# A change to a kernel

A Trainium2 kernel in Tile for eight cores. Each change is traced through the code before it is run; then its result is given, and at the end why.

## The inputs

From the reference program:

~~~python
D_MODEL = 1024
BATCH = 1
SEQ = 128
DEPTH = 2
DEC_BATCH = 1
DEC_SEQ = 1024
PAST_LEN = 256
GRID_W = 64
N_MIXERS = 2
N_HYENA = (DEPTH + 1) // 2
N_MLA = DEPTH // 2
EPS = 1e-6
HY_WIDTH = D_MODEL
SHORT_CONV = 3
FILTER_BANDS = 16
FILTER_EMB = 1 + 2 * FILTER_BANDS
FILTER_HIDDEN = 64
FAST_DECAY_PCT = 0.3
SLOW_DECAY_PCT = 1.5
DECAY_TARGET = 1e-2
N_HEADS = 16
Q_LORA = 384
KV_LORA = 256
QK_NOPE = 64
QK_ROPE = 32
V_HEAD = 64
ROPE_THETA = 10000.0
Q_BLOCK = 128
MLA_IN = Q_LORA + KV_LORA + QK_ROPE + N_HEADS * V_HEAD
kernel_name = 'hybrid_hyena_mla_diffusion_step'
_drawn_inputs = setup_float32
def setup_float32(seed: int = 0) -> dict:
    key = jax.random.key(0)
    ks = iter(jax.random.split(key, 40))
    f32 = jnp.float32
    def nrm(shape, s=1.0):
        return jax.random.normal(next(ks), shape, f32) * s
    D = D_MODEL
    return {
        'x_prompt': nrm((BATCH, SEQ, D)),
        'x_sample': nrm((DEC_BATCH, DEC_SEQ, D)),
        'cache_ckv': nrm((DEC_BATCH, N_MLA, PAST_LEN, KV_LORA)),
        'cache_kpe': nrm((DEC_BATCH, N_MLA, PAST_LEN, QK_ROPE)),
        'c': nrm((DEC_BATCH, D)),
        'c_ctx': nrm((D,)),
        'norm_w': 1.0 + nrm((DEPTH, D), 0.02),
        'ada_w': nrm((DEPTH, D, 3 * D), 0.5 * D ** -0.5),
        'ada_b': nrm((DEPTH, 3 * D), 0.02),
        'hy_w_in': nrm((N_HYENA, D, 4 * HY_WIDTH), D ** -0.5),
        'hy_conv_w': nrm((N_HYENA, SHORT_CONV, 3 * HY_WIDTH), 0.5),
        'hy_conv_b': nrm((N_HYENA, 3 * HY_WIDTH), 0.02),
        'hy_f_w1': nrm((N_HYENA, FILTER_EMB, FILTER_HIDDEN), FILTER_EMB ** -0.5),
        'hy_f_b1': nrm((N_HYENA, FILTER_HIDDEN), 0.02),
        'hy_f_freq': 1.0 + nrm((N_HYENA, FILTER_HIDDEN), 0.1),
        'hy_f_w2': nrm((N_HYENA, FILTER_HIDDEN, FILTER_HIDDEN), FILTER_HIDDEN ** -0.5),
        'hy_f_b2': nrm((N_HYENA, FILTER_HIDDEN), 0.02),
        'hy_f_w3': nrm((N_HYENA, FILTER_HIDDEN, 2 * HY_WIDTH), FILTER_HIDDEN ** -0.5),
        'hy_f_bias': nrm((N_HYENA, HY_WIDTH), 0.1),
        'hy_w_out': nrm((N_HYENA, HY_WIDTH, D), HY_WIDTH ** -0.5),
        'mla_w_in': nrm((N_MLA, D, MLA_IN), D ** -0.5),
        'mla_q_norm': 1.0 + nrm((N_MLA, Q_LORA), 0.02),
        'mla_w_qb': nrm((N_MLA, Q_LORA, N_HEADS * (QK_NOPE + QK_ROPE)), Q_LORA ** -0.5),
        'mla_kv_norm': 1.0 + nrm((N_MLA, KV_LORA), 0.02),
        'mla_w_kvb': nrm((N_MLA, KV_LORA, N_HEADS * (QK_NOPE + V_HEAD)), KV_LORA ** -0.5),
        'mla_w_o': nrm((N_MLA, N_HEADS * V_HEAD, D), (N_HEADS * V_HEAD) ** -0.5),
        'final_norm': 1.0 + nrm((D,), 0.02),
    }
def setup_float32(seed=0):
    import zlib
    import numpy as np
    out = dict(_drawn_inputs(seed))
    spreads = {}
    factors = {'cache_ckv': 8.0,
     'cache_kpe': 8.0,
     'norm_w': 2.977,
     'hy_conv_b': 8.0,
     'hy_f_b1': 8.0,
     'hy_f_freq': 8.0,
     'hy_f_b2': 8.0,
     'hy_f_bias': 3.347,
     'mla_q_norm': 8.0,
     'mla_kv_norm': 7.321,
     'final_norm': 7.588}
    for name, (base, spread) in spreads.items():
        noise = np.random.default_rng([zlib.crc32(name.encode()), seed]).standard_normal(out[name].shape)
        drawn = base * np.exp(spread * noise) if base else spread * noise
        out[name] = __import__('jax').numpy.asarray(drawn.astype(out[name].dtype))
    for name, factor in factors.items():
        out[name] = (out[name] * factor).astype(out[name].dtype)
    return out
def setup_inputs():
    return {k: jnp.asarray(v).astype(jnp.bfloat16) for k, v in setup_float32(0).items()}
~~~

## The kernel

This version passes the check below. Parts that the changes do not touch are left out, as marked.

~~~python
import math
import ml_dtypes
import numpy as np
import concourse.bass as bass
from concourse import mybir
from concourse.kernels.custom_comms.operand import get_peer_info
from concourse.libnrt import PhysicalAddress, logical_to_physical_core_id
from concourse.kernels.custom_comms.mesh import tile_mesh_allgather_device, tile_mesh_alltoall_device
AF = mybir.ActivationFunctionType
ALU = mybir.AluOpType
AX = mybir.AxisListType
BF = mybir.dt.bfloat16
H = mybir.dt.float16
F32 = mybir.dt.float32
G8 = [list(range(8))]
EPS = 1e-6
bf16 = ml_dtypes.bfloat16
def input_shard_spec():
    m = ("core_a", "core_b", "hbm")
    return {
        "ada_w": (None, None, m),
        "ada_b": (None, m),
        "hy_f_bias": (None, m),
        "mla_w_qb": (None, None, m),
        "mla_w_kvb": (None, None, m),
    }
def _consts():
# ... lines 28 to 33 left out
    TF = np.stack([np.cos(ang(t, ke)), np.sin(ang(t, kse)), np.cos(ang(t, ko)), np.sin(ang(t, ko))])
    wce = np.where(m == 0, 1.0, 2.0) / 2048.0
    wo = np.full(512, 2.0 / 2048.0)
    TI = np.stack([(TF[0] * wce).T, (TF[1] * wce).T, (TF[2] * wo).T, (TF[3] * wo).T])
    an2 = lambda k: np.pi * np.outer(t, k) / 1024.0
    TH = np.stack([np.cos(an2(ke)), np.sin(an2(ke)), np.cos(an2(ko)), np.sin(an2(ko))])
# ... lines 40 to 46 left out
    P = np.stack(
# ... lines 48 to 62 left out
    P = np.concatenate([P, ex[None]])
# ... lines 64 to 66 left out
    def feats(L):
        f32 = np.float32
        tt = np.linspace(0.0, 1.0, L, dtype=f32)[:, None]
        w = (f32(2.0 * math.pi / L) * np.arange(L, dtype=f32))[:, None]
        bands = np.linspace(1e-4, 15, 16, dtype=f32)[None, :]
        z = np.concatenate([tt, np.cos(bands * w), -np.sin(bands * w)], axis=-1).astype(np.float32)
        return z.T
# ... lines 74 to 99 left out
def kernel(tc, ins, outs):
    nc = tc.nc
    V, S, T, P = nc.vector, nc.scalar, nc.tensor, nc.gpsimd
    C = {k: nc.inline_tensor(v, name="cst" + k) for k, v in _consts().items()}
# ... lines 104 to 108 left out
    with tc.sbuf_pool(name="main", bufs=1) as sb:
        def tl(shape, dt, name):
            return sb.tile(shape, dt, name=name)
        s1cm = tc.sbuf_pool(name="ph1", bufs=1)
        s1 = s1cm.__enter__()
        adaw = [s1.tile([128, 8, 384], BF, name="adaw%d" % l) for l in range(2)]
        small = tl([38, 128], BF, "small")
        small2 = tl([17, 128], BF, "small2")
        IB = tl([128, 2, 128], BF, "IB")
        PT = tl([128, 9, 128], H, "PT")
        IH = tl([128, 128], H, "IH")
        xrA = s1.tile([128, 4, 1024], BF, name="xrA", tag="xrA")
        xrB = s1.tile([128, 5, 1024], BF, name="xrB", tag="xrB")
        xr = lambda a: xrA[:, a, :] if a < 4 else xrB[:, a - 4, :]
        win = s1.tile([128, 8, 4, 128], BF, name="win")
        zf = s1.tile([99, 1152], BF, name="zf")
        fw1 = s1.tile([99, 64], BF, name="fw1")
        fw2 = s1.tile([64, 64], BF, name="fw2")
        fw3 = s1.tile([64, 2, 128], BF, name="fw3")
        fv3 = s1.tile([3, 64], BF, name="fv3")
        fb = s1.tile([1, 128], BF, name="fb")
        dec = s1.tile([128, 1152], H, name="dec")
        xoA = s1.tile([80, 1024], BF, name="xoA", tag="xoA")
        xoB = s1.tile([64, 1024], BF, name="xoB", tag="xoB")
# ... lines 133 to 138 left out
        wmi = sb.tile([128, 8, 672], BF, name="wmi", tag="wmi")
        def late_loads():
            nc.sync.dma_start(out=xoA[16:80, :], in_=ins["x_sample"][0][c64a, :])
            nc.sync.dma_start(out=xoA[0:16, :], in_=ins["x_prompt"][0][c16, :])
            nc.sync.dma_start(out=xoB[:], in_=ins["x_sample"][0][c64b, :])
            for t_ in range(2):
                nc.sync.dma_start(
                    out=coT[64 + 32 * t_ : 96 + 32 * t_], in_=C["CO"][bass.ds(pid, 1), :, t_, :].rearrange("a p t -> (a p) t")
                )
            nc.sync.dma_start(out=wqb[:], in_=ins["mla_w_qb"][0].rearrange("(k p) n -> p k n", p=128))
            nc.sync.dma_start(out=wkv[:], in_=ins["mla_w_kvb"][0].rearrange("(k p) n -> p k n", p=128))
            nc.sync.dma_start(out=cck[:], in_=ins["cache_ckv"][0, 0].rearrange("(a p) d -> p a d", p=128))
            nc.sync.dma_start(out=ckp[:], in_=ins["cache_kpe"][0, 0].rearrange("(a p) d -> p a d", p=128))
        def tab(nm):
            t_ = s1.tile([128, 4, 4, 512], H, name=nm, tag="tab", bufs=2)
            nc.sync.dma_start(out=t_[:], in_=C[nm][:])
            return t_
        E = mybir.EngineType
# ... lines 157 to 162 left out
        def xload(i):
            nc.sync.dma_start(
                out=(xrA, xrB)[i // 2][:, 2 * (i % 2) : 2 * (i % 2) + 2, :],
                in_=ins["x_sample"][0][256 * i : 256 * i + 256, :].rearrange("(a p) d -> p a d", p=128),
            )
# ... lines 168 to 177 left out
        vecs = tl([128, 55], F32, "vecs")
        vec = lambda key, j=0: vecs[:, rows[key] + j : rows[key] + j + 1]
        epsc = tl([128, 1], F32, "epsc")
        V.memset(epsc[:], EPS)
# ... lines 182 to 186 left out
        x1T = tl([128, 8, 144], H, "x1T")
        mods = tl([128, 2, 2, 24], F32, "mods")
        A = tl([128, 2, 2, 8], F32, "A")
        rcv = tl([128, 8, 144], H, "rcv")
        snd = tl([128, 8, 144], H, "snd")
        xoT = tl([128, 8, 144], BF, "xoT")
        big = tl([128, 4, 8, 144], H, "big")
        with tc.psum_pool(name="ps1", bufs=8) as ps:
            def pb(shape, dt, name):
                return ps.tile(shape, dt, name=name, tag="b")
            pv = pb([128, 38], BF, "pv")
            T.transpose(pv[:], small[:], identb[0:38, 0:38])
            V.tensor_copy(out=vecs[:, 0:38], in_=pv[:])
            sc = tl([128, 8, 2], H, "sc")
            S.activation(
                sc[:].rearrange("p k c -> p c k"), vecs[:, 0:16].rearrange("p (c k) -> p c k", c=2), AF.Silu
            )
            def ada_mine(l):
                pa = pb([128, 3, 2], F32, "pa")
                for b in range(3):
                    for k in range(8):
                        T.matmul(
                            pa[:, b, :], lhsT=adaw[l][:, k, b * 128 : (b + 1) * 128], rhs=sc[:, k, :],
                            start=(k == 0), stop=(k == 7),
                        )
                am = tl([128, 3, 2], F32, "am%d" % l)
                ab = vecs[:, rows["ab"] + 3 * l : rows["ab"] + 3 * l + 3]
                V.tensor_tensor(out=am[:], in0=pa[:], in1=ab.unsqueeze(2).to_broadcast([128, 3, 2]), op=ALU.add)
                return am
            ag = [tl([128, 8, 6], F32, "ag%d" % l) for l in range(2)]
            def ada_gather(l, am):
                tile_mesh_allgather_device(
                    tc, ag[l][:], am[:].rearrange("p b c -> p (b c)"), "R p f -> S p R f", replica_groups=G8
                )
            def ada_mods(l):
                agv = ag[l][:].rearrange("p r (b c) -> p r b c", b=3)
                for cnd in range(2):
                    V.tensor_copy(
                        out=mods[:, l, cnd, :].rearrange("p (r b) -> p r b", b=3), in_=agv[:, :, :, cnd]
                    )
                    V.scalar_tensor_tensor(
                        out=A[:, l, cnd, :], in0=mods[:, l, cnd, 8:16], scalar=1.0,
                        in1=vecs[:, rows["nw"] + 8 * l : rows["nw"] + 8 * l + 8], op0=ALU.add, op1=ALU.mult,
                    )
# ... lines 231 to 233 left out
            hT = s1.tile([128, 8, 1152], H, name="hT", tag="hT")
            fv = tl([64, 8], F32, "fv")
            M = 12582912.0
            hd = s1.tile([64, 1152], F32, name="hd", tag="fA")
            nn = s1.tile([64, 1152], F32, name="nn", tag="fB")
            hq = s1.tile([64, 2, 1152], H, name="hq", tag="fC")
            h2 = s1.tile([64, 1152], H, name="h2")
            hh = s1.tile([128, 2, 1156], H, name="hh")
            hp = s1.tile([128, 2, 2, 512], H, name="hp")
            nrm = tl([128, 6], F32, "nrm")
            xh, pxs = {}, {}
            def sq(a):
                jk = s1.tile([128, 1024], BF, name="jk", bufs=1)
                S.activation(jk[:], xr(a), AF.Square, scale=1.0 / 32, accum_out=ss[:, a : a + 1])
                P.tensor_tensor(out=ss[:, a : a + 1], in0=ss[:, a : a + 1], in1=epsc[:], op=ALU.add)
                P.tensor_tensor(out=rr[:, a : a + 1], in0=ss[:, a : a + 1], in1=mhalf[:], op=ALU.pow)
            def nt(a):
                xh[a] = s1.tile([128, 1024], H, name="xh", bufs=2)
                V.tensor_scalar(xh[a][:], xr(a), rr[:, a : a + 1], None, op0=ALU.mult)
                pxs[a] = pb([128, 8, 128], H, "px")
                for k in range(8):
                    T.transpose(pxs[a][:, k, :], xh[a][:, k * 128 : (k + 1) * 128], ident)
            def ev(a):
                V.tensor_copy(out=hT[:, :, a * 128 : (a + 1) * 128], in_=pxs[a][:])
            pf = {}
            def L1mm(i):
                o, w = zc[i]
                pf[i] = pb([64, 512], F32, "pf")
                T.matmul(pf[i][:, 0:w], lhsT=fw1[:], rhs=zf[:, o : o + w], start=True, stop=True)
            def L2mm(i):
                o, w = zc[i]
                pf[i] = pb([64, 512], F32, "pf")
                T.matmul(pf[i][:, 0:w], lhsT=fw2[:], rhs=hq[:, 0, o : o + w], start=True, stop=False)
                T.matmul(pf[i][:, 0:w], lhsT=fw2[:], rhs=hq[:, 1, o : o + w], start=False, stop=True)
            def La(i, b):
                o, w = zc[i]
                S.activation(hd[:, o : o + w], pf[i][:, 0:w], AF.Identity, scale=fv[:, 3:4], bias=fv[:, b : b + 1])
            def Lv(i):
                o, w = zc[i]
                V.tensor_scalar(nn[:, o : o + w], hd[:, o : o + w], M, -M, op0=ALU.add, op1=ALU.add)
                V.tensor_tensor(out=hd[:, o : o + w], in0=hd[:, o : o + w], in1=nn[:, o : o + w], op=ALU.subtract)
            def L1s(i):
                o, w = zc[i]
                S.activation(nn[:, o : o + w], hd[:, o : o + w], AF.Sin, scale=6.283185)
                S.activation(hq[:, 0, o : o + w], hd[:, o : o + w], AF.Sin, scale=6.283185)
                V.tensor_tensor(
                    out=hq[:, 1, o : o + w], in0=nn[:, o : o + w], in1=hq[:, 0, o : o + w], op=ALU.subtract
                )
            def L2s(i):
                o, w = zc[i]
                S.activation(h2[:, o : o + w], hd[:, o : o + w], AF.Sin, scale=6.283185)
            def hhmm(h, i):
                o, w = zc[i]
                pf["h", h, i] = pb([128, 512], F32, "pf")
                T.matmul(pf["h", h, i][:, 0:w], lhsT=fw3[:, h, :], rhs=h2[:, o : o + w], start=True, stop=True)
            def hhv(h, i):
                o, w = zc[i]
                oo = o if o < 1024 else 1028
                V.tensor_tensor(out=hh[:, h, oo : oo + w], in0=pf["h", h, i][:, 0:w], in1=dec[:, o : o + w], op=ALU.mult)
            def habs(h):
                jk = s1.tile([128, 1024], BF, name="jk", bufs=1)
                S.activation(jk[:], hh[:, h, 0:1024], AF.Abs, accum_out=nrm[:, h : h + 1])
                jk = s1.tile([128, 1024], BF, name="jk", bufs=1)
                S.activation(jk[:, 0:128], hh[:, h, 1028:1156], AF.Abs, accum_out=nrm[:, 2 + h : 3 + h])
            def hfold(h):
                for j, op in enumerate((ALU.add, ALU.subtract)):
                    V.tensor_tensor(out=hp[:, j, h, :], in0=hh[:, h, 0:512], in1=hh[:, h, 1024:512:-1], op=op)
# ... lines 301 to 327 left out
            TH = tab("TH")
# ... lines 329 to 331 left out
            TF = tab("TF")
# ... lines 333 to 337 left out
            wins = s1.tile([128, 8, 4, 128], H, name="wins")
            def mkwins(sl):
                for k in range(8):
                    V.tensor_scalar(wins[:, k, sl, :], win[:, k, sl, :], A[:, 0, 0, k : k + 1], None, op0=ALU.mult)
            bias = tl([128, 4], F32, "bias")
            def mkbias(bs):
                pbi = pb([128, 2], F32, "pbi")
                for i, b in enumerate(bs):
                    for k in range(8):
                        T.matmul(
                            pbi[:, i : i + 1], lhsT=win[:, k, b, :], rhs=shb[:, k : k + 1], start=(k == 0), stop=(k == 7)
                        )
                for i, b in enumerate(bs):
                    V.tensor_copy(out=bias[:, b : b + 1], in_=pbi[:, i : i + 1])
# ... lines 352 to 355 left out
            u = s1.tile([128, 3, 1156], H, name="u", tag="xrA")
            for c0, c1 in ((0, 1), (1025, 1027), (1155, 1156)):
                P.memset(u[:, :, c0:c1], 0.0)
            def pmm(b, i):
                o, w = zc[i]
                pf[b, i] = pb([128, 512], F32, "pf")
                for k in range(8):
                    T.matmul(
                        pf[b, i][:, 0:w], lhsT=(wins if o < 1024 else win)[:, k, b, :], rhs=hT[:, k, o : o + w],
                        start=(k == 0), stop=(k == 7),
                    )
            def pev(b, i):
                o, w = zc[i]
                kw = dict(bias=bias[:, b : b + 1]) if o < 1024 else {}
                if b == 3:
                    oo = o if o < 1024 else 1026
                    S.activation(sgt[:, oo : oo + w], pf[b, i][:, 0:w], AF.Silu, **kw)
                else:
                    d = u[:, b, (1 + o if o < 1024 else 1027) :][:, 0:w]
                    S.activation(d, pf[b, i][:, 0:w], AF.Identity, **kw)
            def conv(b, out, m):
                S.activation(out, u[:, b, 1:1155], AF.Identity, scale=vec("cw1", b), bias=vec("cb", b))
                for j in (0, 2):
                    V.scalar_tensor_tensor(
                        out=out, in0=u[:, b, j : j + 1154], scalar=vec("cw%d" % j, b), in1=out, op0=ALU.mult, op1=ALU.add
                    )
                if m is not None:
                    V.tensor_tensor(out=m, in0=m, in1=out, op=ALU.mult)
# ... lines 384 to 397 left out
            UC = s1.tile([128, 4496], H, name="UC", tag="xrB")
# ... lines 399 to 419 left out
            dg = s1.tile([128, 6, 128], H, name="dg")
# ... lines 421 to 429 left out
            TI = s1.tile([128, 4, 4, 512], H, name="TI", tag="hT")
            nc.sync.dma_start(out=TI[:], in_=C["TI"][:])
            ffT = s1.tile([128, 4, 4, 128], H, name="ffT")
# ... lines 433 to 443 left out
            fpT = s1.tile([128, 2, 128], H, name="fpT")
            p = pb([128, 2, 128], F32, "pf")
            e512 = s1.tile([1, 2, 128], H, name="e512")
# ... lines 447 to 457 left out
            HH = s1.tile([128, 2, 2, 4, 128], H, name="HH")
            HB = s1.tile([128, 2, 4, 128], H, name="HB")
            def spectrum(gs):
                for g, src, par, ri, edge in gs:
                    p = pb([128, 4, 128], F32, "pf")
                    for i in range(4):
                        for kt in range(4):
                            T.matmul(
                                p[:, i, :], lhsT=TH[:, g, kt, i * 128 : (i + 1) * 128], rhs=ffT[:, src, kt, :],
                                start=(kt == 0), stop=(kt == 3 and edge is None),
                            )
                        if edge is not None:
                            T.matmul(p[:, i, :], lhsT=sgn, rhs=e512[:, edge, :], start=False, stop=True)
                    S.copy(out=HH[:, par, ri], in_=p[:])
# ... lines 472 to 479 left out
            uvT = s1.tile([128, 2, 4, 128], H, name="uvT", tag="uvT")
# ... lines 481 to 485 left out
            zpT = s1.tile([128, 128], H, name="zpT")
# ... lines 487 to 489 left out
            Hp = s1.tile([128, 3, 128], H, name="Hp")
# ... lines 491 to 501 left out
            Zp = s1.tile([128, 2, 128], H, name="Zp")
            S.copy(out=Zp[:], in_=pz[:])
            Yp = s1.tile([128, 4, 128], H, name="Yp")
# ... lines 505 to 511 left out
            ZZ = s1.tile([128, 2, 2, 512], H, name="ZZ", tag="fA")
            YY = s1.tile([128, 2, 2, 4, 128], H, name="YY", tag="fB")
            m1 = s1.tile([128, 2, 512], H, name="m1", tag="xh", bufs=2)
            m2 = s1.tile([128, 2, 512], H, name="m2", tag="xh", bufs=2)
            def forward(g, src, par, ri):
                p = pb([128, 4, 128], F32, "pf")
                for i in range(4):
                    for kt in range(4):
                        T.matmul(
                            p[:, i, :], lhsT=TF[:, g, kt, i * 128 : (i + 1) * 128], rhs=uvT[:, src, kt, :],
                            start=(kt == 0), stop=(kt == 3),
                        )
                S.copy(out=ZZ[:, par, ri, :], in_=p[:].rearrange("p i c -> p (i c)"))
            def product(par):
                for ci, m_ in ((0, m1), (1, m2)):
                    h_ = HH[:, par] if (ci == 0 or par == 1) else HB[:]
                    V.tensor_tensor(
                        out=m_[:], in0=h_.rearrange("p r i c -> p r (i c)"),
                        in1=ZZ[:, par, ci, :].unsqueeze(1).to_broadcast([128, 2, 512]), op=ALU.mult,
                    )
                yv = YY[:, par].rearrange("p r i c -> p r (i c)")
                V.tensor_tensor(out=yv[:, 0, :], in0=m1[:, 0, :], in1=m2[:, 1, :], op=ALU.subtract)
                V.tensor_tensor(out=yv[:, 1, :], in0=m1[:, 1, :], in1=m2[:, 0, :], op=ALU.add)
# ... lines 535 to 557 left out
            Qs = s1.tile([128, 512], F32, name="Qs", tag="fC")
            last_act = S.copy(out=Qs[:], in_=pQ[:])
            yy = s1.tile([128, 2, 512], H, name="yy", tag="uvT")
# ... lines 561 to 579 left out
        late = latecm.__enter__()
        def tl2(shape, dt, name):
            return late.tile(shape, dt, name=name)
        wmg = late.tile([128, 8, 1024], BF, name="wmg", tag="wmg")
        csT = late.tile([96, 2, 1024], F32, name="csT", tag="csT")
# ... lines 585 to 594 left out
        gb = tl2([80, 1024], H, "gb")
        gall = tl2([128, 1024], H, "gall")
        x1t = tl2([80, 1024], H, "x1t")
        K = tl2([128, 2, 1408], H, "K")
        Q = tl2([128, 2, 1152], H, "Q")
        VV = tl2([128, 11, 4, 64], H, "VV")
# ... lines 601 to 607 left out
        P.tensor_copy(out=wrk[:, :, 0:32], in_=wmi[:, :, 640:672])
        for g in range(2):
            P.tensor_scalar(wr4[:, :, g, 0, :], kv4[:, :, g, 1, :], -1.0, None, op0=ALU.mult)
            P.tensor_copy(out=wr4[:, :, g, 1, :], in_=kv4[:, :, g, 0, :])
        f2 = lambda t_: t_[:].rearrange("p s t -> p (s t)")
        f3 = lambda t_: t_[:].rearrange("p r s t -> p r (s t)")
        cccm = tc.collective(replica_groups=G8, shared_outs=[f3(kvg), f3(qg)], sems=2)
        cc = cccm.__enter__()
        P.memset(VV[:, :, 1:3, :], 1.0)
        P.memset(K[32:64, 1, :], 0.0)
# ... lines 618 to 624 left out
        P.tensor_copy(out=wqn[:].rearrange("p k (h c) -> p k h c", h=2), in_=wq4[:, :, :, 0:64])
# ... lines 626 to 635 left out
                )
        S.preload_act_table_set("natural_log_exp_and_others")
        s2cm = tc.sbuf_pool(name="ph2", bufs=1)
        s2 = s2cm.__enter__()
        pscm = tc.psum_pool(name="ps2", bufs=1)
        ps = pscm.__enter__()
        ps3 = []
        BUFS = {"s": 3, "x": 3, "v": 2}
        def pb(shape, dt, name, tag="s"):
            if ps3:
                return ps3[0].tile(shape, dt, name=name, tag="v" if tag == "v" else "g", bufs=2 if tag == "v" else 1)
            return ps.tile(shape, dt, name=name, tag=tag, bufs=BUFS[tag])
        p = pb([128, 2, 256], BF, "pt")
        for a in range(2):
            for d in range(2):
                T.transpose(p[:, d, a * 128 : (a + 1) * 128], cck[:, a, d * 128 : (d + 1) * 128], identb)
        V.tensor_copy(out=cT[:], in_=p[:])
# ... lines 653 to 655 left out
        V.tensor_copy(out=K[64:96, 0, 1024:1280], in_=p[64:96, :])
        V.tensor_copy(out=K[0:32, 1, 1024:1280], in_=p[64:96, :])
        xa = s2.tile([128, 8, 144], H, name="xa")
        sq = s2.tile([128, 8, 144], BF, name="sq")
        pss = pb([128, 144], F32, "pss", "v")
        def ssum(mp):
            for k in (2 * mp, 2 * mp + 1):
                T.matmul(pss[:], lhsT=ones, rhs=sq[:, k, :], start=(k == 0), stop=(k == 7))
        for mp in range(4):
            p = pb([128, 2, 144], F32, "po", "x")
            ms = slice(2 * mp, 2 * mp + 2)
            for i in range(2):
                for k in range(8):
# ... lines 669 to 674 left out
            xg = s2.tile([128, 2, 144], H, name="xg", bufs=2)
            V.tensor_tensor(out=xg[:], in0=p[:], in1=big[:, 0, ms, :], op=ALU.mult)
            V.tensor_tensor(out=x1T[:, ms, :], in0=xg[:], in1=xoT[:, ms, :], op=ALU.add)
            S.activation(sq[:, ms, :], x1T[:, ms, :], AF.Square)
            V.tensor_tensor(out=xa[:, ms, :], in0=x1T[:, ms, :], in1=big[:, 1, ms, :], op=ALU.mult)
        ssum(3)
        def grow(dst, o, w, h):
            p = pb([128, 4, 128], F32, "po", "s")
            for j in range(4):
                T.matmul(p[0:w, j, :], lhsT=big[:, 3, 4 * h + j, o : o + w], rhs=ident, start=True, stop=True)
            return lambda: S.copy(out=dst[:, h * 512 : (h + 1) * 512], in_=p[0:w].rearrange("p j c -> p (j c)"))
        def xrow():
            p = pb([128, 8, 128], H, "po", "s")
            for k in range(8):
                T.transpose(p[0:80, k, :], x1T[:, k, 0:80], ident)
            return lambda: S.copy(out=x1t[:], in_=p[0:80].rearrange("p k c -> p (k c)"))
        def rstd(out, p, n):
            S.activation(out, p, AF.Ln, scale=1.0 / n, bias=epsc[:])
            S.activation(out, out, AF.Exp, scale=-0.5)
        r1 = s2.tile([128, 144], F32, name="r1")
        r1b = s2.tile([128, 144], H, name="r1b")
        S.activation(r1[:], pss[:], AF.Ln, scale=1.0 / 1024, bias=epsc[:])
        S.activation(r1b[:], r1[:], AF.Exp, scale=-0.5)
        for f in [grow(gall, 16, 128, 0), grow(gall, 16, 128, 1), xrow()]:
            f()
        h2h = [s2.tile([128, 4, 144], H, name="h2%d" % hf) for hf in range(2)]
        for hf in range(2):
            ms = slice(4 * hf, 4 * hf + 4)
            V.tensor_tensor(
                out=h2h[hf][:], in0=xa[:, ms, :], in1=r1b[:].unsqueeze(1).to_broadcast([128, 4, 144]), op=ALU.mult
            )
            V.tensor_tensor(out=h2h[hf][:], in0=h2h[hf][:], in1=big[:, 2, ms, :], op=ALU.add)
        gg = s2.tile([128, 8, 144], F32, name="gg")
        tg = s2.tile([128, 8, 144], F32, name="tg")
        def gate(mp):
            p = pb([128, 2, 144], F32, "po", "x")
            for i in range(2):
                m = 2 * mp + i
                mm(p[:, i, :], lambda k: wmg[:, k, m * 128 : (m + 1) * 128])
            S.copy(out=gg[:, 2 * mp : 2 * mp + 2, :], in_=p[:])
        def gate_max():
            P.tensor_scalar(tg[:], gg[:], -80.0, None, op0=ALU.max)
        mone = s2.tile([128, 8], F32, name="mone")
        P.memset(mone[:], -1.0)
        def gate_fin(i):
            if i == 0:
                S.activation(tg[:], tg[:], AF.Exp, scale=-1.0)
                P.tensor_scalar(tg[:], tg[:], 1.0, None, op0=ALU.add)
            else:
                P.tensor_tensor(out=tg[:], in0=tg[:], in1=mone[:].unsqueeze(2).to_broadcast([128, 8, 144]), op=ALU.pow)
                P.tensor_tensor(out=sg2[:], in0=tg[:], in1=gg[:], op=ALU.mult)
        minek = s2.tile([128, 3, 144], H, name="minek")
        P.memset(minek[:, 2, :], 0.0)
        mineq = s2.tile([128, 3, 144], H, name="mineq")
        def mm(p, w):
            for k in range(8):
                T.matmul(p, lhsT=w(k), rhs=h2h[k // 4][:, k % 4, :], start=(k == 0), stop=(k == 7))
        if True:
            lat, rl = {}, {}
            def lat_mm(key, c0, nt, tag):
                lat[key] = pb([128, nt, 144], F32, "po", tag)
                for i in range(nt):
                    mm(lat[key][:, i, :], lambda k: wmi[:, k, c0 + i * 128 : c0 + (i + 1) * 128])
                sq_ = s2.tile([128, nt, 144], BF, name="sq" + key)
                S.activation(sq_[:], lat[key][:], AF.Square)
                return sq_
            def lat_norm(key, sq_, nt, out):
                pr = pb([128, 144], F32, "po", "v")
                for i in range(nt):
                    T.matmul(pr[:], lhsT=ones, rhs=sq_[:, i, :], start=(i == 0), stop=(i == nt - 1))
                r = s2.tile([128, 144], F32, name="r" + key)
                rstd(r[:], pr[:], 128 * nt)
                for i in range(nt):
                    V.scalar_tensor_tensor(
                        out=out[:, i, :], in0=lat[key][:, i, :], scalar=vec(key, i), in1=r[:], op0=ALU.mult, op1=ALU.mult
                    )
# ... lines 751 to 757 left out
            k1 = s2.tile([128, 144], F32, name="k1")
# ... lines 759 to 771 left out
        wog = late.tile([128, 8, 1024], H, name="wog", tag="wmg")
        def fold(*ks):
            for k in ks:
                P.tensor_tensor(out=wog[:, k, :], in0=wo[:, k, :], in1=gall[:], op=ALU.mult)
        o2 = [tl2([128, 8, w], H, "o2%d" % i) for i, (o, w) in enumerate(groups)]
        s3 = late
        stg = s3.tile([128, 3, 128], H, name="stg")
        def ksl(slot, o, w):
            if o < 1024:
                return kvg[:, o // 128 : (o + w) // 128, slot, 16:144]
            if o < 1280:
                return cT[:, slot, o - 1024 : o - 1024 + w]
            return stg[:, slot, o - 1280 : o - 1280 + w]
        def kexp(parts, tag):
            p = pb([128, 512], F32, "pt", tag)
            o0 = parts[0][0]
            w0 = sum(w for _, w in parts)
            for o, w in parts:
                for k in range(2):
                    T.matmul(
                        p[:, o - o0 : o - o0 + w], lhsT=wkn[:, k, :], rhs=ksl(k, o, w), start=(k == 0), stop=(k == 1)
                    )
            return p, o0, w0
        def kput(pk, h, eng):
            p, o0, w0 = pk
            r = slice(64 * h, 64 * h + 64)
            if eng is S:
                S.copy(out=K[r, h, o0 : o0 + w0], in_=p[r, 0:w0])
            else:
                V.tensor_copy(out=K[r, h, o0 : o0 + w0], in_=p[r, 0:w0])
        def krope(h):
            p0 = 64 - 64 * h
            E_ = P if h else V
            E_.tensor_copy(
                out=K[p0 : p0 + 32, h, 0:1024].rearrange("p (r t) -> p r t", r=8), in_=kvg[64:96, :, 2, 16:144]
            )
            E_.tensor_copy(out=K[p0 : p0 + 32, h, 1280:1408], in_=stg[64:96, 2, :])
        scale = 1.0 / math.sqrt(96.0)
        qt1 = s2.tile([96, 2, 512], H, name="qt1")
        qsl = {0: (16, 64), 512: (80, 64), 1024: (0, 16)}
        def qexp(o, w):
            c0, cw = qsl[o]
            p = pb([128, 512], F32, "pt", "x")
            for k in range(3):
                T.matmul(p[:, 0:w], lhsT=wqn[:, k, :], rhs=qg[:, :, k, c0 : c0 + cw], start=(k == 0), stop=(k == 2))
            S.activation(Q[0:64, 0, o : o + w], p[0:64, 0:w], AF.Copy, scale=-scale)
            S.activation(Q[64:128, 1, o : o + w], p[64:128, 0:w], AF.Copy, scale=-scale)
        def qrope(o, w):
            c0, cw = qsl[o]
            for j in range(2 if o < 1024 else 1):
                p = pb([96, 512], F32, "pt", "s")
                for k in range(3):
                    T.matmul(
                        p[:, 0:w], lhsT=wqr[:, j, k, :], rhs=qg[:, :, k, c0 : c0 + cw], start=(k == 0), stop=(k == 2)
                    )
                if o < 1024:
                    V.tensor_tensor(out=qt1[:, j, :], in0=p[:], in1=csT[:, j, o : o + w], op=ALU.mult)
            for h in range(2):
                p0 = 64 - 64 * h
                if o < 1024:
                    (P if o else V).tensor_tensor(
                        out=Q[p0 : p0 + 32, h, o : o + w], in0=qt1[p0 : p0 + 32, 0, :], in1=qt1[p0 : p0 + 32, 1, :],
                        op=ALU.add,
                    )
                else:
                    V.tensor_scalar(Q[p0 : p0 + 32, h, o : o + w], p[p0 : p0 + 32, 0:w], -scale, None, op0=ALU.mult)
        wvv = wkv[:].rearrange("p k (h c) -> p k h c", h=2)
        def vexp(k0):
            kts = list(range(k0, min(k0 + 4, 11)))
            p = pb([128, 4, 2, 64], F32, "pt", "s")
            for i, kt in enumerate(kts):
                for k in range(2):
                    T.matmul(
                        p[:, i], lhsT=ksl(k, kt * 128, 128), rhs=wvv[:, k, :, 64:128], start=(k == 0), stop=(k == 1)
                    )
            S.copy(out=VV[:, k0 : k0 + len(kts), 0:4:3, :], in_=p[:, 0 : len(kts)])
        mx = s3.tile([128, 3, 18], F32, name="mx")
        nm = s3.tile([128, 18], F32, name="nm")
        KQ = [(0, 96), (0, 128)]
        tiles = [(h, 4 * g + j) for g in range(2) for h in range(2) for j in range(4)]
        tiles.insert(8, None)
        col = lambda i: i if i < 9 else i + 1
        blkpo = {}
        sco = {}
        KEYS = ((0, 512), (512, 512), (1024, 256))
        def score(i, j):
            p = ps3[0].tile([128, 512], F32, name="sc", tag="s", bufs=5)
            sco[i, j] = p
            if tiles[i] is None:
                for h in range(2):
                    lo, hi = KQ[h]
                    T.matmul(
                        p[:, 128 * h : 128 * h + 128], lhsT=Q[lo:hi, h, 1024:1152], rhs=K[lo:hi, h, 1280:1408],
                        start=True, stop=True,
                    )
                return
            h, qt = tiles[i]
            lo, hi = KQ[h]
            k0, kw = KEYS[j]
            T.matmul(
                p[:, 0:kw], lhsT=Q[lo:hi, h, qt * 128 : (qt + 1) * 128], rhs=K[lo:hi, h, k0 : k0 + kw], start=True, stop=True
            )
        def soft(i):
            c = col(i)
            e = eS[:, i % 3, :]
            if tiles[i] is None:
                p = sco[i, 0]
                V.tensor_reduce(nm[:, c : c + 2], p[:, 0:256].rearrange("p (n w) -> p n w", n=2), AX.X, ALU.min)
                parts, nb = [(p[:, 128 * j : 128 * j + 128], 128 * j, 128, c + j) for j in range(2)], 2
            else:
                for j, (k0, kw) in enumerate(KEYS):
                    V.tensor_reduce(mx[:, j, c : c + 1], sco[i, j][:, 0:kw], AX.X, ALU.min)
                V.scalar_tensor_tensor(
                    out=nm[:, c : c + 1], in0=mx[:, 0, c : c + 1], scalar=mx[:, 1, c : c + 1], in1=mx[:, 2, c : c + 1],
                    op0=ALU.min, op1=ALU.min,
                )
                parts, nb = [(sco[i, j][:, 0:kw], k0, kw, c) for j, (k0, kw) in enumerate(KEYS)], 10
            for src, k0, kw, cc_ in parts:
                S.activation(e[:, k0 : k0 + kw], src, AF.Exp, scale=-1.0, bias=nm[:, cc_ : cc_ + 1])
            nc.sync.dma_start_transpose(out=eT[:, i % 4, 0:nb, :], in_=e[:, 0 : 128 * nb])
        def norm(po, c0, h, q0, qw):
            n0, d0 = (0, 64) if h == 0 else (64, 0)
            den = s3.tile([128, 512], F32, name="den", tag="den", bufs=2)
            S.activation(den[n0 : n0 + 64, 0:qw], po[d0 : d0 + 64, c0 : c0 + qw], AF.Ln)
            S.activation(den[n0 : n0 + 64, 0:qw], den[n0 : n0 + 64, 0:qw], AF.Exp, scale=-1.0)
            late_v.append(lambda: norm_v(po, den, c0, h, q0, qw))
        late_v = []
        def norm_v(po, den, c0, h, q0, qw):
# ... lines 900 to 902 left out
            elif q0 < 512:
                dst = o2[0][:, q0 // 64 : (q0 + qw) // 64, 16:80]
            else:
                dst = o2[1][:, (q0 - 512) // 64 : (q0 - 512 + qw) // 64, :]
            nr = qw // dst.shape[2]
            V.tensor_tensor(
                out=dst[n0 : n0 + 64], in0=po[n0 : n0 + 64, c0 : c0 + qw].rearrange("p (r t) -> p r t", r=nr),
                in1=den[n0 : n0 + 64, 0:qw].rearrange("p (r t) -> p r t", r=nr), op=ALU.mult,
            )
        def pv(i):
            if tiles[i] is None:
                po = pb([128, 256], F32, "pv", "v")
                for h in range(2):
# ... lines 916 to 918 left out
                    )
                return lambda: [norm(po, 128 * h, h, 1024, 128) for h in range(2)]
            h, qt = tiles[i]
            j = qt % 4
            if j == 0:
                blkpo[h, qt // 4] = pb([128, 512], F32, "pv", "v")
            po = blkpo[h, qt // 4]
            for kt in range(10):
                T.matmul(
                    po[:, 128 * j : 128 * j + 128], lhsT=VV[:, kt, 2 * h : 2 * h + 2, :], rhs=eT[:, i % 4, kt, :],
                    start=(kt == 0), stop=(kt == 9),
                )
            return (lambda: norm(po, 0, h, 512 * (qt // 4), 512)) if j == 3 else None
        for o in (0, 512):
            qexp(o, 512), qrope(o, 512)
        V.tensor_copy(
            out=stg[:].rearrange("p j (r t) -> p j r t", r=8), in_=kvg[:, :, :, 0:16].rearrange("p r j t -> p j r t")
        )
        krope(0), krope(1)
        pk = [kexp(((0, 512),), "x"), kexp(((512, 512),), "x"), kexp(((1024, 256), (1280, 128)), "x")]
        kput(pk[0], 0, S), kput(pk[1], 0, V), kput(pk[2], 0, S)
        kput(pk[0], 1, S), kput(pk[1], 1, V), kput(pk[2], 1, S)
        pscm.__exit__(None, None, None)
        pscm = tc.psum_pool(name="ps3", bufs=1)
        ps3.append(pscm.__enter__())
        eS = late.tile([128, 3, 1280], H, name="eS", tag="csT")
        eT = sb.tile([128, 4, 10, 128], H, name="eT", tag="wmi")
        LAG = 4
        sides = {
            0: [lambda: vexp(0)],
            1: [lambda: vexp(4)],
            2: [lambda: vexp(8)],
            3: [lambda: gate(3), gate_max],
            4: [lambda: gate_fin(0)],
            5: [lambda: qexp(1024, 128)],
            6: [lambda: qrope(1024, 128), lambda: gate_fin(1)],
            8: [lambda: fold(0, 1, 2, 3, 4, 5, 6, 7)],
            9: [lambda: grow(gb, 0, 80, 0)()],
            10: [lambda: grow(gb, 0, 80, 1)()],
        }
        for i in range(17):
            score(i, 0)
            if tiles[i]:
                score(i, 1)
            fin = pv(i - LAG) if i >= LAG else None
            for f in sides.get(i, ()):
                f()
            if tiles[i]:
                score(i, 2)
            soft(i)
# ... lines 969 to 972 left out
        r2 = [s3.tile([128, 8, w], H, name="r2%d" % gi) for gi, (o, w) in enumerate(groups)]
        og = [s3.tile([128, 8, w], H, name="og%d" % gi) for gi, (o, w) in enumerate(groups)]
        ya = [wout[0:80], ya1[:]]
        yb = [s3.tile([w, 1024], BF, name="y%d" % gi) for gi, (o, w) in enumerate(groups)]
        jk = s3.tile([80, 1024], BF, name="jk")
        x2 = s3.tile([80, 1024], F32, name="x2")
        sts = [s3.tile([w, 2], F32, name="sts%d" % gi) for gi, (o, w) in enumerate(groups)]
# ... lines 980 to 982 left out
        ) as cc:
            def send(gi):
                n = cc.remote_dma_broadcast_einops(r2[gi][:], o2[gi][:], remote_sem=cc.sems[gi], rearrange=a2a)
                cc.wait_inc(cc.sems[gi], n, acquire=[r2[gi][:]])
# ... lines 987 to 1004 left out
            def store(*pieces):
                for arm in tc.SwitchCoreId([E.SP], n=256):
                    if arm.logical % 8 == 0:
                        for dst, own, got in pieces:
                            dv = dst.rearrange("(r p) d -> p r d", r=8)
                            nc.sync.dma_start(out=dv[:, 0], in_=own)
                        for dst, own, got in pieces:
                            dv = dst.rearrange("(r p) d -> p r d", r=8)
                            nc.sync.dma_start(out=dv[:, 1:8], in_=got[:, 1:8])
            def ogate(gi):
                o, w = groups[gi]
                V.tensor_tensor(out=og[gi][:], in0=r2[gi][:], in1=sg2[:, :, o : o + w], op=ALU.mult)
            def rms(gi, parts):
                w = groups[gi][1]
                t_ = sts[gi]
                for src, c_, a_ in parts:
                    S.activation(jk[0:w, c_], src, AF.Square, scale=1.0 / 32, accum_out=t_[:, a_ : a_ + 1])
                if len(parts) == 2:
                    V.tensor_tensor(out=t_[:, 0:1], in0=t_[:, 0:1], in1=t_[:, 1:2], op=ALU.add)
                S.activation(t_[:, 0:1], t_[:, 0:1], AF.Ln, bias=epsc[0:w])
                S.activation(t_[:, 1:2], t_[:, 0:1], AF.Exp, scale=-0.5)
            w0 = groups[0][1]
            pf0 = s3.tile([80, 1024], H, name="pf0", tag="pf")
            pw = {}
            def t0_mm(n_):
                c_ = slice(n_ * 512, (n_ + 1) * 512)
                pw[n_] = pb([w0, 512], F32, "pw", "v")
                for k in range(8):
                    T.matmul(pw[n_][:], lhsT=og[0][:, k, :], rhs=wo[:, k, c_], start=(k == 0), stop=(k == 7))
            def t0_res(n_):
                c_ = slice(n_ * 512, (n_ + 1) * 512)
                V.tensor_tensor(out=x2[:, c_], in0=pw[n_][:], in1=gb[:, c_], op=ALU.mult)
                V.tensor_tensor(out=x2[:, c_], in0=x2[:, c_], in1=x1t[:, c_], op=ALU.add)
            def states():
                for d, (slot, cw) in enumerate(((0, 128), (1, 128), (2, 32))):
                    p0 = 64 if slot == 2 else 0
                    p = pb([128, 128], H, "pt")
                    T.transpose(p[:, 0:cw], stg[p0 : p0 + cw, slot, :], ident[p0 : p0 + cw, p0 : p0 + cw])
                    sto = s3.tile([128, 128], BF, name="sto%d" % d)
                    V.tensor_copy(out=sto[:, 0:cw], in_=p[:, 0:cw])
                    if slot < 2:
                        nc.sync.dma_start(out=outs[2][0, 0][:, slot * 128 : (slot + 1) * 128], in_=sto[:])
                    else:
                        nc.sync.dma_start(out=outs[3][0, 0], in_=sto[:, 0:32])
            def t0_norm():
                for n_ in range(2):
                    c_ = slice(512 * n_, 512 * n_ + 512)
                    P.tensor_tensor(out=pf0[:, c_], in0=x2[:, c_], in1=fnb[0:w0, c_], op=ALU.mult)
                rms(0, [(x2[:, 512 * n_ : 512 * n_ + 512], slice(512 * n_, 512 * n_ + 512), n_) for n_ in range(2)])
                V.tensor_scalar(yb[0][:], pf0[:], sts[0][:, 1:2], None, op0=ALU.mult)
            while late_v:
# ... lines 1056 to 1061 left out
            fin()
            while late_v:
                late_v.pop(0)()
            send(1)
            ogate(0)
            t0_mm(0), t0_mm(1)
            p1t = [ps3[0].tile([64, 512], F32, name="p1", tag="s", bufs=5) for n_ in range(2)]
            p1 = [t_[:] for t_ in p1t]
            for k in range(8):
                T.matmul(
                    p1[k // 4][:, (k % 4) * 128 : (k % 4 + 1) * 128], lhsT=x1T[:, k, 80:144], rhs=ident,
                    start=(k % 4 == 0), stop=False,
                )
# ... lines 1075 to 1079 left out
            to_first(2, ya[0], yb[0][:])
            for n_ in range(2):
                for k in range(8):
                    T.matmul(
                        p1[n_], lhsT=og[1][:, k, :], rhs=wog[:, k, n_ * 512 : n_ * 512 + 512],
                        start=False, stop=(k == 7),
                    )
# ... lines 1087 to 1089 left out
            pf1 = s3.tile([64, 1024], H, name="pf1", tag="pf")
            for n_ in range(2):
                c_ = slice(512 * n_, 512 * n_ + 512)
                V.tensor_tensor(out=pf1[:, c_], in0=p1[n_], in1=fnb[0:64, c_], op=ALU.mult)
            rms(1, [(p1[n_], slice(512 * n_, 512 * n_ + 512), n_) for n_ in range(2)])
            V.tensor_scalar(yb[1][:], pf1[:], sts[1][:, 1:2], None, op0=ALU.mult)
            to_first(3, ya[1], yb[1][:])
            store((outs[1][0][512:1024, :], yb[1][:], ya[1]))
        pscm.__exit__(None, None, None)
        s2cm.__exit__(None, None, None)
        latecm.__exit__(None, None, None)
        man.__exit__(None, None, None)
~~~

## The check

Each version is built for the chip and then run in the instruction-level simulator with its race detector on. The run must end, and the outputs must be finite and agree with the reference within bounds. A version can fail by a data race, a semaphore race, a deadlock, NaN or inf, wrong values, a read of memory that it has not written, or a refusal by the build. The simulator fills memory that was never written with NaN and refuses most reads of bytes that still belong to an earlier tile. Tile gives a tile its slot at its first write; tiles of one tag take their slots in the order in which the code first writes them, while other ready work may be reordered; a deadlock over slots is found when the kernel is built.

## Change 1, to the kernel above

~~~diff
--- before.py
+++ after.py
@@ -639,11 +639,10 @@
         s2 = s2cm.__enter__()
         pscm = tc.psum_pool(name="ps2", bufs=1)
         ps = pscm.__enter__()
-        ps3 = []
-        BUFS = {"s": 3, "x": 3, "v": 2}
+        BUFS = {"s": 5, "v": 2, "g": 1}
+        side_tag = ["s"]
         def pb(shape, dt, name, tag="s"):
-            if ps3:
-                return ps3[0].tile(shape, dt, name=name, tag="v" if tag == "v" else "g", bufs=2 if tag == "v" else 1)
+            tag = "v" if tag == "v" else side_tag[-1]
             return ps.tile(shape, dt, name=name, tag=tag, bufs=BUFS[tag])
         p = pb([128, 2, 256], BF, "pt")
         for a in range(2):
@@ -714,14 +713,12 @@
             S.copy(out=gg[:, 2 * mp : 2 * mp + 2, :], in_=p[:])
         def gate_max():
             P.tensor_scalar(tg[:], gg[:], -80.0, None, op0=ALU.max)
-        mone = s2.tile([128, 8], F32, name="mone")
-        P.memset(mone[:], -1.0)
         def gate_fin(i):
-            if i == 0:
-                S.activation(tg[:], tg[:], AF.Exp, scale=-1.0)
-                P.tensor_scalar(tg[:], tg[:], 1.0, None, op0=ALU.add)
+            hv = slice(4 * (i % 2), 4 * (i % 2) + 4)
+            if i < 6:
+                kw = dict(bias=1.0) if i // 2 == 1 else dict(scale=-1.0)
+                S.activation(tg[:, hv], tg[:, hv], AF.Ln if i // 2 == 1 else AF.Exp, **kw)
             else:
-                P.tensor_tensor(out=tg[:], in0=tg[:], in1=mone[:].unsqueeze(2).to_broadcast([128, 8, 144]), op=ALU.pow)
                 P.tensor_tensor(out=sg2[:], in0=tg[:], in1=gg[:], op=ALU.mult)
         minek = s2.tile([128, 3, 144], H, name="minek")
         P.memset(minek[:, 2, :], 0.0)
@@ -816,9 +813,9 @@
                 T.matmul(p[:, 0:w], lhsT=wqn[:, k, :], rhs=qg[:, :, k, c0 : c0 + cw], start=(k == 0), stop=(k == 2))
             S.activation(Q[0:64, 0, o : o + w], p[0:64, 0:w], AF.Copy, scale=-scale)
             S.activation(Q[64:128, 1, o : o + w], p[64:128, 0:w], AF.Copy, scale=-scale)
-        def qrope(o, w):
+        def qrope(o, w, js=(0, 1)):
             c0, cw = qsl[o]
-            for j in range(2 if o < 1024 else 1):
+            for j in js if o < 1024 else (0,):
                 p = pb([96, 512], F32, "pt", "s")
                 for k in range(3):
                     T.matmul(
@@ -826,10 +823,12 @@
                     )
                 if o < 1024:
                     V.tensor_tensor(out=qt1[:, j, :], in0=p[:], in1=csT[:, j, o : o + w], op=ALU.mult)
+            if 0 in js and 1 not in js:
+                return
             for h in range(2):
                 p0 = 64 - 64 * h
                 if o < 1024:
-                    (P if o else V).tensor_tensor(
+                    (P if o or h else V).tensor_tensor(
                         out=Q[p0 : p0 + 32, h, o : o + w], in0=qt1[p0 : p0 + 32, 0, :], in1=qt1[p0 : p0 + 32, 1, :],
                         op=ALU.add,
                     )
@@ -849,13 +848,13 @@
         nm = s3.tile([128, 18], F32, name="nm")
         KQ = [(0, 96), (0, 128)]
         tiles = [(h, 4 * g + j) for g in range(2) for h in range(2) for j in range(4)]
-        tiles.insert(8, None)
-        col = lambda i: i if i < 9 else i + 1
+        tiles.insert(10, None)
+        col = lambda i: i if i < 11 else i + 1
         blkpo = {}
         sco = {}
         KEYS = ((0, 512), (512, 512), (1024, 256))
         def score(i, j):
-            p = ps3[0].tile([128, 512], F32, name="sc", tag="s", bufs=5)
+            p = ps.tile([128, 512], F32, name="sc", tag="s", bufs=5)
             sco[i, j] = p
             if tiles[i] is None:
                 for h in range(2):
@@ -929,8 +928,7 @@
                     start=(kt == 0), stop=(kt == 9),
                 )
             return (lambda: norm(po, 0, h, 512 * (qt // 4), 512)) if j == 3 else None
-        for o in (0, 512):
-            qexp(o, 512), qrope(o, 512)
+        qexp(0, 512), qrope(0, 512)
         V.tensor_copy(
             out=stg[:].rearrange("p j (r t) -> p j r t", r=8), in_=kvg[:, :, :, 0:16].rearrange("p r j t -> p j r t")
         )
@@ -938,23 +936,23 @@
         pk = [kexp(((0, 512),), "x"), kexp(((512, 512),), "x"), kexp(((1024, 256), (1280, 128)), "x")]
         kput(pk[0], 0, S), kput(pk[1], 0, V), kput(pk[2], 0, S)
         kput(pk[0], 1, S), kput(pk[1], 1, V), kput(pk[2], 1, S)
-        pscm.__exit__(None, None, None)
-        pscm = tc.psum_pool(name="ps3", bufs=1)
-        ps3.append(pscm.__enter__())
+        side_tag.append("g")
         eS = late.tile([128, 3, 1280], H, name="eS", tag="csT")
         eT = sb.tile([128, 4, 10, 128], H, name="eT", tag="wmi")
         LAG = 4
         sides = {
-            0: [lambda: vexp(0)],
-            1: [lambda: vexp(4)],
-            2: [lambda: vexp(8)],
-            3: [lambda: gate(3), gate_max],
-            4: [lambda: gate_fin(0)],
-            5: [lambda: qexp(1024, 128)],
-            6: [lambda: qrope(1024, 128), lambda: gate_fin(1)],
-            8: [lambda: fold(0, 1, 2, 3, 4, 5, 6, 7)],
-            9: [lambda: grow(gb, 0, 80, 0)()],
-            10: [lambda: grow(gb, 0, 80, 1)()],
+            0: [lambda: gate(3), gate_max],
+            1: [lambda: vexp(0)],
+            2: [lambda: vexp(4)],
+            3: [lambda: vexp(8)],
+            4: [lambda: qexp(512, 512), lambda: gate_fin(0)],
+            5: [lambda: qrope(512, 512, (0,)), lambda: gate_fin(1), lambda: fold(0, 1)],
+            6: [lambda: qrope(512, 512, (1,)), lambda: gate_fin(2), lambda: fold(2, 3, 4)],
+            7: [lambda: qexp(1024, 128), lambda: gate_fin(3)],
+            8: [lambda: qrope(1024, 128), lambda: gate_fin(4)],
+            9: [lambda: gate_fin(5), lambda: gate_fin(6), lambda: fold(5, 6, 7)],
+            10: [lambda: grow(gb, 0, 80, 0)()],
+            11: [lambda: grow(gb, 0, 80, 1)()],
         }
         for i in range(17):
             score(i, 0)
@@ -1065,7 +1063,7 @@
             send(1)
             ogate(0)
             t0_mm(0), t0_mm(1)
-            p1t = [ps3[0].tile([64, 512], F32, name="p1", tag="s", bufs=5) for n_ in range(2)]
+            p1t = [ps.tile([64, 512], F32, name="p1", tag="s", bufs=5) for n_ in range(2)]
             p1 = [t_[:] for t_ in p1t]
             for k in range(8):
                 T.matmul(
~~~

### Trace

1. The hunks, in order.
 - PSUM pool: `ps3` goes. `BUFS = {"s": 5, "v": 2, "g": 1}`, and `pb` maps any tag but "v" to `side_tag[-1]`.
 - `gate_fin`: `mone` and the pow go. Exp, Ln and Exp run on halves of `tg`.
 - `qrope`: gains `js`, an early return, and `P if o or h else V`.
 - Tiles: `None` moves from index 8 to 10, and `col` follows.
 - `score` and `p1t` use `ps`.
 - `qexp/qrope(512)` leave the prologue.
 - The pool switch becomes `side_tag.append("g")`. `sides` is rearranged.

2. PSUM space. The slots are 5+2+1 = 8, each one bank at most: `[128, 512]` F32 is 2048 B, `[128, 8, 128]` H is 2048 B, and `[128, 3, 144]` F32 is 1728 B. The Trainium skill's PSUM page gives 8 banks of 2 KiB, so the pool just fits. The explicit `bufs=5` in `score` and `p1t` agrees with `BUFS`.

3. Can tag "s", which now also carries the former "x" tiles, run out before the append?
 - Former capacity was 3+3; now it is 5.
 - `grow, grow, xrow` hold three at once, then are copied out.
 - `pk` holds three; `qexp(0)` and `qrope(0)` before it release theirs through their own readers.
 - The `lat` tiles live until `lat_norm`, at most one per key, and a gate tile is copied at once. Their calls are partly left out.
 - The printed holders never reach six. `pss` and `pr` are in "v" as before.

4. Tag "g" has one slot. Its writers in code order are gate(3), vexp(0), vexp(4), vexp(8), qexp(512), qrope(512, j=0), qrope(512, j=1), qexp(1024), qrope(1024), grow, grow, later `states`. Each is read out by instructions issued in the same side function, before the next is written. `qrope(1024)` reads its `p` twice on V, then releases it. No holder needs a later "g" tile.

5. Gate arithmetic.
 - Calls 0 and 1: `i // 2 == 0`, Exp with scale -1 on halves 0:4 and 4:8.
 - Calls 2 and 3: Ln with `bias=1.0`.
 - Calls 4 and 5: Exp with scale -1. Call 6: the product.
 - The result is exp(-ln(1+e^-x)) = 1/(1+e^-x), the former value.
 - `gate_max` fills all of `tg` at i=0, after gate(3) fills the last quarter of `gg`. With the clamp at -80, e^80 is about 5.5e34, inside fp32.
 - The skill's ScalarE page allows an immediate bias, and the preloaded set holds both exp and ln.
 - No remaining printed line names `mone`. Call 6 runs on P over SBUF, which is legal.

6. `qrope` splits.
 - `js=(0,)`: j=0 writes `qt1[:, 0]`, then returns.
 - `js=(1,)`: writes `qt1[:, 1]` and does both adds.
 - For o=1024 the loop is `(0,)`, and the return is not taken because the default `js` holds 1, so `p` exists.
 - The h=1 add on P reads and writes SBUF partitions 0:32, without PSUM. For o=0, Tile orders the later `qt1` writes after both readers.

7. Who writes Q before each score? i=0..7 use qt 0..3, columns 0:512, from the prologue. i=8, 9 and 11 on use columns 512:1024, written by sides 4 and 6. The `None` tile at i=10 reads 1024:1152, written by sides 7 and 8. Every write precedes its read in code.

8. Columns. `None` uses 10 and 11; i=9 gives 9, i=11 gives 12, i=16 gives 17. `nm` and `mx` have 18 columns, so nothing overlaps.

9. "v" slots. Block writes come at pv(0), pv(4), pv(8), pv(10) and pv(13).
 - pv(8) at i=12 needs the first block free; that block ended at pv(3), i=7.
 - pv(10) at i=14 needs the second block, ended at pv(7), i=11.
 - pv(13) comes after the loop and can take the `None` slot, whose norms are queued from i=14.
 - The popping lines are left out, but none of these norms depends on the block that waits for the slot.
 - For pv(i-4) before soft(i), the `eT[:, i % 4]` reuse is unchanged.

10. `eS` takes tag "csT" in `late`, and `csT` is now read later. `eS` is first written by Exp in `soft(0)`; `csT` is last read by V in `qrope(512, 512, (1,))` at side 6. Is there a cycle? `eS` waits for the release of `csT`, which waits for all accessors, including that later multiply. What does the multiply need? Its PSUM tile, `wqr`, `qg`, and the "g" chain ahead of it: gate(3), the three vexp calls, qexp(512), qrope j=0. gate(3) reads `wmg` and `h2h`; vexp reads `kvg`, `cT` and `stg`; qexp reads `wqn` and `qg`. None reads `eS`, `eT` or a score tile.

11. Is there an indirect edge? qexp(512) writes Q columns 512:1024, while scores 0 to 4 read columns 0:512, so no bytes overlap. `VV` columns are read by pv but written by vexp before. `qt1` depends only on qrope(0). Scores 1 onward stall on "s" slots, because soft(0) cannot free all its tiles, but "g" is a separate tag. With other ready work reordered ahead, the chain runs, `csT` is released, then soft(0) proceeds. If dependencies on Q were coarser than bytes, qexp(512) would wait on score(4), which waits on soft, and the build would deadlock. That is the weak point. The Tile dependency is traced on accesses, and the reordering lets ACT, PE and V take the side work first. The aliasing costs overlap rather than correctness.

12. `wog` on tag "wmg": gate(3), the last `wmg` reader, is at i=0; fold(0, 1) at i=5 writes first. Folds cover 0,1 / 2,3,4 / 5,6,7, all eight. `eT` on "wmi" is unchanged in order.

13. Removing the pool exit removes only the boundary between pools. Score tiles follow `pk` in "s", each waiting for the release of the tile that held its slot. `pscm` still exits before `s2cm` at the end, so the stack order holds.

14. Weighing: values, indices, space and first writes all close. The riskiest access is the read of `csT` in `qrope(512, ...)` after `eS` claims its slot. It is closed by `V.tensor_tensor(out=qt1[:, j, :], in0=p[:], in1=csT[:, j, o : o + w], op=ALU.mult)`, which depends on nothing from `eS`, so the slot wait has a way out. The forecast is a pass, with a slot deadlock at build as the main alternative.

Verdict before the run: it passes the check (chance of passing: 64 in 100).

### Result

The version deadlocked.

~~~text
concourse.bass_interp.DeadlockException: Deadlock detected!
Tile sc_1533 (needed by I-1534, InstMatmult from kernel.py::870) is waiting for a slot of tag 's' of pool 'ps2' (bufs=5); all of that tag's slots are held by sc_1486, sc_1488, sc_1509, sc_1519, sc_1521.
Tile eS_1484 (needed by I-1515, InstActivation from kernel.py::889) is waiting for a slot of tag 'csT' of pool 'late' (bufs=1); all of that tag's slots are held by csT_1099.
If the tiles on a line above must be live at the same time, raise bufs= for their tag or give some of them another tag.
Core 0, ins I-1516, InstActivation from kernel.py::889 deadlocked waiting for instruction I-1515, InstActivation from kernel.py::889 to start in instruction I-1516
Core 0, ins I-1517, InstActivation from kernel.py::889 deadlocked waiting for instruction I-1516, InstActivation from kernel.py::889 to start in instruction I-1517
Core 0, ins I-1518, InstDmaTransposeAnt from kernel.py::890 deadlocked waiting for instruction I-1516, InstActivation from kernel.py::889 to complete in instruction I-1518
Core 0, ins I-1518, InstDmaTransposeAnt from kernel.py::890 deadlocked waiting for instruction I-1515, InstActivation from kernel.py::889 to complete in instruction I-1518
Core 0, ins I-1532, InstTensorCopy from kernel.py::846 deadlocked waiting for instruction I-1517, InstActivation from kernel.py::889 to start in instruction I-1532
Core 0, ins I-1537, InstTensorReduce from kernel.py::882 deadlocked waiting for instruction I-1534, InstMatmult from kernel.py::870 to complete in instruction I-1537
Core 0, ins I-1538, InstTensorScalarPtr from kernel.py::883 deadlocked waiting for instruction I-1537, InstTensorReduce from kernel.py::882 to complete in instruction I-1538
Core 0, ins I-1539, InstActivation from kernel.py::889 deadlocked waiting for instruction I-1538, InstTensorScalarPtr from kernel.py::883 to complete in instruction I-1539
Core 0, ins I-1539, InstActivation from kernels/tile_
~~~

## Trying a fix

Steps 10 and 11 saw that `eS` waits for `csT`, but supposed that reordering would break the cycle. The message shows otherwise. `eS_1484` waits for `csT_1099`, so I-1515, the first Exp of `soft(0)`, stands; I-1516 and I-1517 follow it. I-1532, the copy of `vexp(0)` at i=1, waits for I-1517 to start. The one "g" slot is therefore never freed for `vexp(4)`, and `qrope(512, 512, ...)`, the last reader of `csT`, lies behind it. `sc_1533` is `score(1, 2)`: the five "s" slots hold three tiles of i=0 and two of i=1. The message is cut. Moving `qrope(512)` into the sides set it off. A repair must end every `csT` read before `soft(0)`. `qt1` is idle after `qrope(0, 512)` and has exactly the shape of the second half, so it can carry those factors without new space, and the split stays.

~~~diff
--- before.py
+++ after.py
@@ -823,5 +823,6 @@
                     )
                 if o < 1024:
-                    V.tensor_tensor(out=qt1[:, j, :], in0=p[:], in1=csT[:, j, o : o + w], op=ALU.mult)
+                    cs = qt1[:, j, :] if o else csT[:, j, 0:512]
+                    V.tensor_tensor(out=qt1[:, j, :], in0=p[:], in1=cs, op=ALU.mult)
             if 0 in js and 1 not in js:
                 return
@@ -930,4 +931,5 @@
             return (lambda: norm(po, 0, h, 512 * (qt // 4), 512)) if j == 3 else None
         qexp(0, 512), qrope(0, 512)
+        V.tensor_copy(out=qt1[:], in_=csT[:, :, 512:1024])
         V.tensor_copy(
             out=stg[:].rearrange("p j (r t) -> p j r t", r=8), in_=kvg[:, :, :, 0:16].rearrange("p r j t -> p j r t")
~~~

The last printed read of `csT` becomes a copy in the prologue, after the adds of `qrope(0, 512)`; nothing it needs waits for `eS`. Both sides are `[96, 2, 512]` in F32, and each later multiply overwrites exactly the half of `qt1` that it reads, once per j. No space or slot is added. The remaining risk is a fault the deadlock hid, in the moved tiles, the "v" turns or the Ln and Exp gate; the printed lines show none. Chance of passing: 85 in 100.

The patched version passed the check.

The pass confirms that with every printed `csT` read ahead of the loop the build finds an order and no second fault shows; the version was not run on a chip. The patch cures the fault. It gives up no part of the change, but adds one copy on V, and the second half's factors now wait for the adds of `qrope(0, 512)` before they enter `qt1`. Returning only `qrope(512, 512)` to the prologue is another place to mend, not run. The sentence that a repair must end every `csT` read before `soft(0)` is too strict: a tag of its own for `eS` would break the same wait, if SBUF has the room, which the printed lines do not settle.

## Why change 1 failed

The deciding rule, from the message: ScalarE work here stayed in the order written, so a copy written after an Exp waits for that Exp to start. A slot whose tile is read by such a copy is then freed only after the Exp, however independent the data are.

In the passing kernel the prologue loop `for o in (0, 512)` placed every `csT` read of `qrope` before the first Exp of `soft(0)`, so the tag that `eS` shares was free in time.

The printed part of the message lists no wait for "g"; that link is read from the code.

On a chip. The build stops while the instructions are being ordered, so no program exists and nothing reaches a chip.

The trace in hindsight. Step 10 found the right pair, `eS` and `csT`, then followed the "g" chain only by the buffers that each call reads. Step 11's "the reordering lets ACT, PE and V take the side work first", "the chain runs, `csT` is released, then soft(0) proceeds" and "The aliasing costs overlap rather than correctness" are false. Its "Scores 1 onward stall" is off by two tiles: the first two score tiles of i=1 hold slots in the message, and the third waits. Step 11 says '"g" is a separate tag', but a "g" slot is freed by `S.copy(out=VV[:, k0 : k0 + len(kts), 0:4:3, :], ...)`, on the engine that runs the Exp. The Trainium skill's PSUM page also calls ScalarE's queue strict FIFO. Step 4's "No holder needs a later "g" tile" missed that a holder's reader may be blocked.

Step 11 placed the weak point in coarse dependencies on Q; the printed part of the message names none. Step 14's "depends on nothing from `eS`" is false through engine order, and with it "the slot wait has a way out". The patched version makes it true of the `csT` reads by moving them, while the multiplies stay in sides 5 and 6. The arithmetic in steps 2, 5, 8 and 9 recounts correctly.

To carry over. When a change moves the last reader of a tile past the first write of another tile that must wait for its slot, follow the reader's chain through the evacuation of each slot it needs and the order of the engine doing it, as well as through data dependencies.
